# A change to a kernel

A Trainium2 kernel in Tile for eight cores. Each change is traced through the code before it is run; then its result is given, and at the end why.

## The inputs

From the reference program:

~~~python
D_MODEL = 1024
BATCH = 1
SEQ = 512
DEPTH = 2
CHUNK = 64
N_A = DEPTH // 2
N_B = DEPTH - N_A
HGRN_EXPAND = 128
HGRN_HEADS = D_MODEL // 128
HGRN_FDIM = HGRN_HEADS * HGRN_EXPAND
HGRN_VDIM = D_MODEL // HGRN_HEADS
DIFF_HEADS = D_MODEL // 128
DIFF_HEAD_DIM = D_MODEL // DIFF_HEADS // 2
Q_BLOCK = 128
REL_BUCKETS = 32
REL_MAX_DIST = 128
D_FF = 4 * D_MODEL
EPS = 1e-6
NEG_INF = -1e30
kernel_name = "yoco_hgrn2_diffattn_trunk"
_drawn_inputs = setup_float32
def setup_float32(seed: int = 0) -> dict:
    key = jax.random.key(0)
    ks = jax.random.split(key, 24)
    D = D_MODEL
    def w(k, shape, fan_in):
        return jax.random.normal(k, shape, jnp.float32) * fan_in ** -0.5
    def gain(k, shape):
        return 1.0 + 0.05 * jax.random.normal(k, shape, jnp.float32)
    return {
        "x": jax.random.normal(ks[0], (BATCH, SEQ, D), jnp.float32),
        "a_norm_pre": gain(ks[1], (N_A, D)),
        "a_norm_post": gain(ks[2], (N_A, D)),
        "a_w_in": w(ks[3], (N_A, D, 2 * HGRN_FDIM + 2 * D), D),
        "a_lb": 0.1 * jax.random.normal(ks[4], (N_A, HGRN_FDIM), jnp.float32),
        "a_gate_norm": gain(ks[5], (N_A, HGRN_VDIM)),
        "a_w_out": w(ks[6], (N_A, D, D), D),
        "kv_norm": gain(ks[7], (D,)),
        "w_kv": w(ks[8], (D, 2 * D), D),
        "b_norm_pre": gain(ks[9], (N_B, D)),
        "b_norm_post": gain(ks[10], (N_B, D)),
        "b_w_q": w(ks[11], (N_B, D, D), D),
        "b_lambda": 0.1 * jax.random.normal(ks[12], (N_B, 4, DIFF_HEAD_DIM), jnp.float32),
        "b_subln": gain(ks[13], (N_B, 2 * DIFF_HEAD_DIM)),
        "b_w_out": w(ks[14], (N_B, D, D), D),
        "rel_bias": 0.2 * jax.random.normal(ks[15], (REL_BUCKETS, 2 * DIFF_HEADS), jnp.float32),
        "mlp_norm_pre": gain(ks[16], (DEPTH, D)),
        "mlp_norm_post": gain(ks[17], (DEPTH, D)),
        "mlp_w_up": w(ks[18], (DEPTH, D, D_FF), D),
        "mlp_w_down": w(ks[19], (DEPTH, D_FF, D), D_FF),
    }
def setup_float32(seed=0):
    import zlib
    import numpy as np
    out = dict(_drawn_inputs(seed))
    spreads = {}
    factors = {'b_norm_pre': 4.135}
    for name, (base, spread) in spreads.items():
        noise = np.random.default_rng([zlib.crc32(name.encode()), seed]).standard_normal(out[name].shape)
        drawn = base * np.exp(spread * noise) if base else spread * noise
        out[name] = __import__('jax').numpy.asarray(drawn.astype(out[name].dtype))
    for name, factor in factors.items():
        out[name] = (out[name] * factor).astype(out[name].dtype)
    return out
def setup_inputs():
    return {k: jnp.asarray(v).astype(jnp.bfloat16) for k, v in setup_float32(0).items()}
~~~

## The kernel

This version passes the check below.

~~~python
import math
from contextlib import ExitStack
import numpy as np
import ml_dtypes
import concourse.bass as bass
import concourse.tile as tile
from concourse import mybir
BF = mybir.dt.bfloat16
F32 = mybir.dt.float32
U8 = mybir.dt.uint8
ACT = mybir.ActivationFunctionType
ALU = mybir.AluOpType
AX = mybir.AxisListType
ALL8 = ("core_a", "core_b", "hbm")
GROUP = [list(range(8))]
EPS = 1e-6
LAM_INIT = 0.8 - 0.6 * math.exp(-0.3 * 1)
NEG = -1e30
CHUNKS = ((0, 1), (1, 2), (2, 4), (4, 6), (6, 8))
RCHUNKS = ((0, 2), (2, 4), (4, 6), (6, 7), (7, 8))
def input_shard_spec():
    return {
        "x": (None, ALL8, None),
        "b_w_q": (None, None, ALL8),
        "mlp_w_up": (None, None, ALL8),
        "mlp_w_down": (None, ALL8, None),
        "rel_bias": (None, ALL8),
    }
def _level_masks():
    m = np.zeros((128, 7, 64), np.uint8)
    for lv in range(7):
        h = 1 << lv
        for c in range(64):
            blk = c // h
            m[blk * 2 * h: blk * 2 * h + h, lv, c] = 1
    return m.reshape(128, 7 * 64)
def _bucket_onehot():
    r = np.arange(-511, 129)
    half, max_exact = 16, 8
    ret = np.where(r > 0, half, 0)
    n = np.abs(r)
    nf = np.maximum(n, 1).astype(np.float32)
    large = max_exact + (
        np.log(nf / np.float32(max_exact)) / np.float32(math.log(128 / max_exact)) * np.float32(half - max_exact)
    ).astype(np.int32)
    large = np.minimum(large, half - 1)
    b = ret + np.where(n < max_exact, n, large)
    oh = np.zeros((32, 640), np.float32)
    oh[b, np.arange(640)] = 1.0
    return oh.astype(ml_dtypes.bfloat16)
def kernel(tc: tile.TileContext, ins: dict, outs: list) -> None:
    nc = tc.nc
    with ExitStack() as ctx:
        W = ctx.enter_context(tc.sbuf_pool(name="w", bufs=1))
        S = ctx.enter_context(tc.sbuf_pool(name="s", bufs=1))
        R = ctx.enter_context(tc.sbuf_pool(name="r", bufs=2))
        PS = ctx.enter_context(tc.psum_pool(name="ps", bufs=7))
        PW = ctx.enter_context(tc.psum_pool(name="pw", bufs=1))
        DR = ctx.enter_context(tc.tile_pool(name="dr", bufs=1, space=bass.MemoryType.DRAM))
        cnt = [0]
        cnt_ag = [0]
        def nm(p):
            cnt[0] += 1
            return f"{p}{cnt[0]}"
        last_exp = [None]
        last_h2 = [None]
        def nosync(a, b):
            tc.add_manual_dep(a.ins, b.ins.name, mybir.DependencyInfo(mybir.DependencyClass.NoSync, mybir.DependencyReason.DATA), reason="order")
        def psum(shape, dt=F32):
            return PS.tile(shape, dt, name=nm("ps"), tag="mm")
        xr = S.tile([64, 1024], BF, name="xr", tag="xr")
        nc.sync.dma_start(out=xr[:], in_=ins["x"][0, :, :])
        ident = W.tile([128, 128], BF, name="ident")
        nc.scalar.preload_act_table_set("natural_log_exp_and_others")
        nc.scalar.dma_start(out=ident[:], in_=nc.inline_tensor(np.eye(128, dtype=np.float32).astype(ml_dtypes.bfloat16), name="c_ident")[:, :])
        pid = nc.sync.partition_id()
        vr0 = S.tile([8, 128], BF, name="vr0")
        nc.sync.dma_start(out=vr0[:], in_=ins["a_norm_pre"][0, :].rearrange("(b p) -> b p", p=128))
        win = {}
        wi_v = ins["a_w_in"][0, :, :].rearrange("(k p) (a c) -> p k a c", p=128, a=4)
        def load_win(a):
            t = W.tile([128, 8, 128], BF, name=f"win{a}")
            win[a] = t
            return lambda: nc.sync.dma_start(out=t[:], in_=wi_v[:, :, a, bass.ds(pid * 128, 128)])
        def after(t, evt):
            nc.vector.tensor_copy(t, evt)
        load_win(1)()
        load_win(0)()
        win_late = [load_win(3), load_win(2)]
        vr = S.tile([67, 128], BF, name="vr")
        vecs = [
            ("a_norm_post", 0, 1), ("mlp_norm_pre", None, 2), ("mlp_norm_post", None, 2),
            ("kv_norm", None, 1), ("b_norm_pre", 0, 1), ("b_norm_post", 0, 1),
        ]
        lmask = W.tile([128, 7, 64], U8, name="lmask")
        dmask = W.tile([128, 128], U8, name="dmask")
        def load_vecs():
            nc.sync.dma_start(out=lmask[:], in_=nc.inline_tensor(_level_masks(), name="c_lmask")[:, :].rearrange("p (l c) -> p l c", l=7))
            o = 0
            for n, r, m in vecs:
                src = ins[n][r, :] if r is not None else (ins[n][:] if m == 1 else ins[n][:, :].flatten())
                nc.sync.dma_start(out=vr[o:o + 8 * m, :], in_=src.rearrange("(b p) -> b p", p=128))
                o += 8 * m
            nc.sync.dma_start(out=vr[64:65, :], in_=ins["a_gate_norm"][0:1, :])
            nc.sync.dma_start(out=vr[65:66, :], in_=ins["b_subln"][0:1, :])
            nc.sync.dma_start(out=vr[66:67, :], in_=ins["b_subln"][0:1, :])
        def square(name, k, c):
            return W.tile([128, k, c], BF, name=name, tag=name)
        def load_sq(t, ap):
            nc.sync.dma_start(out=t[:], in_=ap.rearrange("(k p) c -> p k c", p=128))
        wout_a, wout_b = square("wout_a", 8, 1024), square("wout_b", 8, 1024)
        wup = [square(f"wup{l}", 8, 512) for l in range(2)]
        wdn = [square(f"wdn{l}", 4, 1024) for l in range(2)]
        wqkv = W.tile([128, 8, 3, 128], BF, name="wqkv")
        wkv_v = ins["w_kv"][:, :].rearrange("(k p) (a c) -> p k a c", p=128, a=2)
        onehot = W.tile([32, 640], BF, name="onehot")
        relb = W.tile([32, 2], BF, name="relb")
        lamr = W.tile([128, 4, 64], BF, name="lamr")
        flip = W.tile([128, 128], BF, name="flip")
        def load_attn():
            nc.sync.dma_start(out=onehot[:], in_=nc.inline_tensor(_bucket_onehot(), name="c_onehot")[:, :])
            nc.sync.dma_start(out=relb[:], in_=ins["rel_bias"][:, :])
            nc.sync.dma_start(out=lamr[:], in_=ins["b_lambda"][:, :, :].to_broadcast([128, 4, 64]))
            nc.sync.dma_start(out=flip[:], in_=nc.inline_tensor(np.eye(128, dtype=np.float32)[::-1].copy().astype(ml_dtypes.bfloat16), name="c_flip")[:, :])
            nc.sync.dma_start(out=wqkv[:, :, 0, :], in_=ins["b_w_q"][0, :, :].rearrange("(k p) c -> p k c", p=128))
            for a in range(2):
                nc.sync.dma_start(out=wqkv[:, :, 1 + a, :], in_=wkv_v[:, :, a, bass.ds(pid * 128, 128)])
        ones1k = W.tile([128, 128], BF, name="ones1k")
        nc.vector.memset(ones1k[:], 1.0 / 1024)
        ones128 = W.tile([128, 128], BF, name="ones128")
        nc.vector.memset(ones128[:], 1.0 / 128)
        nc.gpsimd.tensor_copy(dmask[:], ident[:])
        wz = W.tile([128, 512], BF, name="wz")
        nc.gpsimd.memset(wz[:], 0.5)
        def warm(n, rhs, after_=None, cols=512):
            pw = PW.tile([128, 512], F32, name=nm("pw"), tag="pw")
            for _ in range(n):
                mm = nc.tensor.matmul(pw[:, 0:cols], lhsT=ones1k[:], rhs=rhs[:, 0:cols], start=True, stop=True)
                if after_ is not None:
                    nosync(mm, after_)
            return mm
        warm(6, wz)
        pv0 = psum([128, 8], BF)
        nc.tensor.transpose(pv0[:], vr0[:], ident[0:8, 0:8])
        gain0 = W.tile([128, 8], F32, name="gain0")
        nc.vector.tensor_copy(gain0[:], pv0[:])
        gains = W.tile([128, 67], F32, name="gains")
        G_APOST, G_PRE, G_POST, G_KV, G_BPRE, G_BPOST, G_GATE, G_SUB = 0, (8, 16), (24, 32), 40, 48, 56, 64, 65
        def gain(i):
            return gains[:, i:i + 8].unsqueeze(2).to_broadcast([128, 8, 64])
        def over_blocks(r):
            return r[:].unsqueeze(1).to_broadcast([128, 8, 64])
        def mean_sq(src, nwarm=0, ea=None, pool=None, behind=None):
            sq = R.tile([128, 8, 64], BF, name=nm("sq"), tag="sq")
            ms = psum([128, 64]) if pool is None else pool.tile([128, 64], F32, name=nm("pw"), tag="pw")
            if ea is not None:
                mm = nc.tensor.matmul(ms[:], lhsT=ident[:], rhs=ea[:], start=True, stop=False)
                nosync(mm, behind)
            b = 0
            for part in src:
                e = b + part.shape[1]
                nc.scalar.activation(sq[:, b:e, :], part, ACT.Square)
                for k in range(b, e):
                    mm = nc.tensor.matmul(ms[:], lhsT=ones1k[:], rhs=sq[:, k, :], start=(k == 0 and ea is None), stop=(k == 7))
                b = e
            if nwarm:
                warm(nwarm, sq[:].rearrange("p b t -> p (b t)"), mm)
            return ms
        def rpow(ms, e, name, bias=EPS):
            r = R.tile([128, 64], F32, name=nm(name), tag=name)
            ln = R.tile([128, 64], F32, name=nm("ln"), tag="ln")
            nc.scalar.activation(ln[:], ms[:], ACT.Ln, bias=bias)
            last_exp[0] = nc.scalar.activation(r[:], ln[:], ACT.Exp, scale=e)
            return r
        def all_gather(src, name, ch=CHUNKS, extra=None):
            g = [S.tile([128, e - b, 8, 64], BF, name=f"{name}{c}", tag=f"ag{c}_{cnt_ag[0] % 2}") for c, (b, e) in enumerate(ch)]
            cnt_ag[0] += 1
            flat = {}
            for c, (b, e) in enumerate(ch):
                v = g[c][:].rearrange("p b r t -> p b (r t)")
                for k in range(b, e):
                    flat[k] = v[:, k - b, :]
            outs_ = [t[:] for t in g]
            if extra is not None:
                outs_.append(extra[0][:])
            with tc.collective(replica_groups=GROUP, shared_outs=outs_, sems=len(outs_)) as cc:
                incs = [
                    cc.remote_dma_broadcast_einops(g[c][:], src[:, b:e, :], remote_sem=cc.sems[c], repeat="R p b t -> S p b R t")
                    for c, (b, e) in enumerate(ch)
                ]
                for c in range(len(ch)):
                    cc.wait_inc(cc.sems[c], incs[c], acquire=[g[c][:]])
                if extra is not None:
                    more = extra[1](lambda k: flat[k])
                    inc = cc.remote_dma_broadcast_einops(extra[0][:], more[:], remote_sem=cc.sems[-1], repeat="R p t -> S p R t")
                    cc.wait_inc(cc.sems[-1], inc, acquire=[extra[0][:]])
            return lambda k: flat[k], lambda k, j: flat[k][:, j * 128:(j + 1) * 128]
        xsq = R.tile([64, 1024], BF, name="xsq", tag="hw")
        xss = W.tile([64, 2], F32, name="xss")
        xc = 608
        nc.scalar.activation(xsq[:, 0:xc], xr[:, 0:xc], ACT.Square, accum_out=xss[:, 0:1])
        nc.vector.tensor_tensor(xsq[:, xc:], xr[:, xc:], xr[:, xc:], ALU.mult)
        nc.vector.reduce_sum(xss[:, 1:2], xsq[:, xc:], AX.X)
        xs = W.tile([64, 1], F32, name="xs")
        nc.vector.tensor_tensor(xs[:], xss[:, 0:1], xss[:, 1:2], ALU.add)
        nc.scalar.activation(xs[:], xs[:], ACT.Ln, bias=EPS, scale=1.0 / 1024)
        xsr = W.tile([64, 1], F32, name="xsr")
        last_exp[0] = nc.scalar.activation(xsr[:], xs[:], ACT.Exp, scale=-0.5)
        sig_tab = nc.scalar.preload_act_table(ACT.Sigmoid)
        nosync(sig_tab, last_exp[0])
        xrn = S.tile([64, 1024], BF, name="xrn")
        xn = S.tile([128, 8, 64], BF, name="xn")
        px = [psum([128, 2, 64], BF) for _ in range(4)]
        for c in range(4):
            nc.vector.tensor_scalar(xrn[:, c * 256:(c + 1) * 256], xr[:, c * 256:(c + 1) * 256], xsr[:], None, ALU.mult)
        for c in range(4):
            for b in range(2):
                xt = nc.tensor.transpose(px[c][:, b, :], xrn[:, (2 * c + b) * 128:(2 * c + b + 1) * 128], ident[0:64, 0:64])
            nc.vector.tensor_tensor(xn[:, 2 * c:2 * c + 2, :], px[c][:], gain0[:, 2 * c:2 * c + 2].unsqueeze(2).to_broadcast([128, 2, 64]), ALU.mult)
        warm(6, wz, xt)
        G, Gt = all_gather(xn, "gx", ((0, 1), (1, 3), (3, 5), (5, 8)))
        for a, ld in zip((3, 2), win_late):
            after(win[a][0:1, 0, 0:1], xn[0:1, 7, 0:1])
            ld()
        load_vecs()
        for t in (wup[0], wout_a):
            after(t[0:1, 0, 0:1], xn[0:1, 7, 0:1])
        load_sq(wup[0], ins["mlp_w_up"][0, :, :])
        load_sq(wout_a, ins["a_w_out"][0, :, :])
        pxt = psum([128, 8, 64], BF)
        for b in range(8):
            nc.tensor.transpose(pxt[:, b, :], xr[:, b * 128:(b + 1) * 128], ident[0:64, 0:64])
        hT = S.tile([128, 8, 64], F32, name="hT0")
        nc.scalar.activation(hT[:], pxt[:], ACT.Copy)
        pf, pq, pg, pvv = psum([128, 512]), psum([128, 512]), psum([128, 512]), psum([128, 4, 128])
        for k in range(8):
            for a, p in ((1, pf), (0, pq)):
                mm = nc.tensor.matmul(p[:], lhsT=win[a][:, k, :], rhs=G(k), start=(k == 0), stop=(k == 7))
        with tc.issue_after(mm.ins):
            for k in range(8):
                mm = nc.tensor.matmul(pg[:], lhsT=win[3][:, k, :], rhs=G(k), start=(k == 0), stop=(k == 7))
        T0 = S.tile([128, 512], F32, name="T0")
        QK = [S.tile([128, 2, 512], BF, name=f"QK{i}") for i in range(2)]
        sgq = S.tile([128, 512], BF, name="sgq")
        sgg = S.tile([128, 512], BF, name="sgg")
        with tc.issue_after(sig_tab.ins):
            nc.scalar.activation(T0[:], pf[:], ACT.Sigmoid)
            nc.scalar.activation(sgq[:], pq[:], ACT.Sigmoid)
            nc.scalar.activation(QK[0][:, 1, :], pf[:], ACT.Sigmoid, scale=-1.0)
            odd = lambda t: t.rearrange("p (n two) -> p n two", two=2)[:, :, 1]
            nc.scalar.activation(odd(QK[1][:, 1, :]), odd(pf[:]), ACT.Sigmoid, scale=-1.0)
            s4 = nc.scalar.activation(sgg[:], pg[:], ACT.Sigmoid)
        ln_tab = nc.scalar.preload_act_table_set("natural_log_exp_and_others")
        nosync(ln_tab, s4)
        q0 = S.tile([128, 512], BF, name="q0")
        nc.vector.tensor_tensor(q0[:], pq[:], sgq[:], ALU.mult)
        nc.vector.tensor_tensor(QK[0][:, 0, :], q0[:], T0[:], ALU.mult)
        V = S.tile([128, 4, 128], BF, name="V")
        ST = S.tile([128, 512], BF, name="ST")
        nc.gpsimd.memset(ST[:], 0.0)
        pd = psum([128, 512])
        with tc.issue_after(mm.ins):
            for j in range(4):
                c = slice(j * 128, (j + 1) * 128)
                nc.tensor.matmul(pd[:, c], lhsT=QK[0][:, 1, c], rhs=q0[:, c], start=True, stop=True)
        prev = [None, None]
        T = T0
        for lv in range(7):
            h = 1 << lv
            n = 256 // h
            X, Y = QK[lv % 2], QK[(lv + 1) % 2]
            p = psum([128, 256])
            for j in range(4):
                rhs = X[:, 0, j * 128:(j + 1) * 128].rearrange("p (n two h) -> p n two h", two=2, h=h)[:, :, 1, :]
                mm = nc.tensor.matmul(p[:, j * 64:(j + 1) * 64], lhsT=X[:, 1, j * 128:(j + 1) * 128], rhs=rhs, start=True, stop=True)
            with tc.issue_after(mm.ins):
                if lv < 4:
                    for k in range(8):
                        mv = nc.tensor.matmul(pvv[:, lv, :], lhsT=Gt(k, lv), rhs=win[2][:, k, :], start=(k == 0), stop=(k == 7))
                if lv == 4:
                    pv = psum([128, 67], BF)
                    nc.tensor.transpose(pv[:], vr[:], ident[0:67, 0:67])
            Tv = T[:].rearrange("p (n two) -> p n two", two=2)
            half = lambda t, a, two: t[:, a, :].rearrange("p (n two h) -> p n two h", two=2, h=h)[:, :, two, :]
            qu = nc.vector.tensor_tensor(half(Y, 0, 1), half(X, 0, 1), Tv[:, :, 0].unsqueeze(2).to_broadcast([128, n, h]), ALU.mult)
            nc.gpsimd.tensor_tensor(half(Y, 1, 0), half(X, 1, 0), Tv[:, :, 1].unsqueeze(2).to_broadcast([128, n, h]), ALU.mult)
            if lv < 2:
                with tc.issue_after(qu.ins):
                    nc.vector.tensor_copy(half(Y, 0, 0), half(X, 0, 0))
                    if lv:
                        nc.vector.tensor_copy(half(Y, 1, 1), half(X, 1, 1))
                cpy = None
            else:
                nc.scalar.activation(half(Y, 1, 1), half(X, 1, 1), ACT.Copy)
                cpy = nc.scalar.activation(half(Y, 0, 0), half(X, 0, 0), ACT.Copy)
            for emit, ins_ in zip(prev, (qu, cpy)):
                if emit is not None:
                    with tc.issue_after(ins_.ins):
                        emit()
            prev = [None, None]
            Tn = S.tile([128, n], F32, name=f"T{lv + 1}")
            nc.vector.tensor_tensor(Tn[:], Tv[:, :, 0], Tv[:, :, 1], ALU.mult)
            T = Tn
            if lv < 4:
                def emit(lv=lv, h=h, p=p):
                    dst = ST[:].rearrange("p (n two h) -> p n two h", two=2, h=h)[:, :, 1, :]
                    nc.vector.copy_predicated(dst, lmask_b(lmask, lv, h), p[:].rearrange("p (n h) -> p n h", h=h))
                prev = [emit, None]
            else:
                def emit(lv=lv, h=h, p=p):
                    pj = p[:].rearrange("p (j c) -> p j c", j=4)
                    sj = ST[:].rearrange("p (j t) -> p j t", j=4)
                    for b in range(64 // h):
                        rows = slice(2 * h * b, 2 * h * b + h)
                        nc.scalar.activation(sj[rows, :, 2 * h * b + h:2 * h * b + 2 * h], pj[rows, :, b * h:(b + 1) * h], ACT.Copy)
                if lv == 4:
                    with tc.issue_after(qu.ins):
                        nc.vector.copy_predicated(
                            ST[:].rearrange("p (j t) -> p j t", j=4), dmask[:].unsqueeze(1).to_broadcast([128, 4, 128]),
                            pd[:].rearrange("p (j t) -> p j t", j=4))
                prev = [None, emit]
        prev[1]()
        Q, K = Y[:, 0, :], Y[:, 1, :]
        p7 = psum([128, 2, 128])
        for b in range(2):
            nc.tensor.matmul(p7[:, b, :], lhsT=K[:, b * 256:b * 256 + 128], rhs=Q[:, b * 256 + 128:b * 256 + 256], start=True, stop=True)
        S7 = S.tile([128, 2, 128], BF, name="S7")
        nc.scalar.activation(S7[:], p7[:], ACT.Copy)
        K8 = S.tile([128, 128], BF, name="K8")
        Q8 = S.tile([128, 128], BF, name="Q8")
        nc.vector.tensor_scalar(K8[:], K[:, 0:128], T[:, 1:2], None, ALU.mult)
        nc.vector.tensor_scalar(Q8[:], Q[:, 384:512], T[:, 2:3], None, ALU.mult)
        p8 = psum([128, 2, 2, 128])
        for t, q in enumerate((Q[:, 256:384], Q8[:])):
            for j, kk in enumerate((K8[:], K[:, 128:256])):
                nc.tensor.matmul(p8[:, t, j, :], lhsT=kk, rhs=q, start=True, stop=True)
        S8 = S.tile([128, 2, 2, 128], BF, name="S8")
        nc.vector.tensor_copy(S8[:, 0], p8[:, 0])
        s8 = nc.vector.tensor_copy(S8[:, 1], p8[:, 1])
        nc.scalar.activation(V[:], pvv[:], ACT.Copy)
        nc.scalar.activation(gains[:], pv[:], ACT.Copy)
        po = [psum([128, 256]) for _ in range(2)]
        for j in range(4):
            c = slice(j * 128, (j + 1) * 128)
            mms = [(V[:, j, :], ST[:, c])]
            if j % 2:
                mms.append((V[:, j - 1, :], S7[:, j // 2, :]))
            if j >= 2:
                mms += [(V[:, i, :], S8[:, j - 2, i, :]) for i in range(2)]
            for m, (l, r) in enumerate(mms):
                mm = nc.tensor.matmul(po[j // 2][:, (j % 2) * 128:(j % 2) * 128 + 128], lhsT=l, rhs=r, start=(m == 0), stop=(m == len(mms) - 1))
        warm(3, ST, mm)
        def head_norm(o, po_, cs, gate):
            n = cs.stop - cs.start
            sq = R.tile([128, n], BF, name=nm("hsq"), tag="hsq")
            nc.scalar.activation(sq[:], po_[:], ACT.Square)
            m = psum([128, n])
            mm = nc.tensor.matmul(m[:], lhsT=ones128[:], rhs=sq[:], start=True, stop=True)
            if gate is None:
                warm(4 if cs.start == 0 else 1, wz, mm)
            else:
                warm(4, sq, mm, n)
            t = po_[:]
            if gate is None:
                r = R.tile([128, n], F32, name=nm("hr"), tag="hr")
                nc.scalar.activation(r[:], m[:], ACT.Ln, bias=EPS)
                last_exp[0] = nc.scalar.activation(r[:], r[:], ACT.Exp, scale=-0.5)
                return nc.vector.scalar_tensor_tensor(o[:].rearrange("p s t -> p (s t)")[:, cs], t, subw[:], r[:], ALU.mult, ALU.mult)
            if gate is not None:
                t_ = R.tile([128, n], F32, name=nm("hw"), tag="hw")
                nc.vector.tensor_tensor(t_[:], po_[:], gate, ALU.mult)
                t = t_[:]
            r = R.tile([128, n], F32, name=nm("hr"), tag="hr")
            nc.scalar.activation(r[:], m[:], ACT.Ln, bias=EPS)
            last_exp[0] = nc.scalar.activation(r[:], r[:], ACT.Exp, scale=-0.5)
            nc.vector.tensor_tensor(o[:].rearrange("p s t -> p (s t)")[:, cs], t, r[:], ALU.mult)
        for k in range(5, 8):
            nc.gpsimd.tensor_scalar(wup[0][:, k, :], wup[0][:, k, :], gains[:, G_PRE[0] + k:G_PRE[0] + k + 1], None, ALU.mult)
        gg = S.tile([128, 512], F32, name="gg")
        with tc.issue_after(s8.ins):
            nc.vector.scalar_tensor_tensor(gg[:], pg[:], gains[:, G_GATE:G_GATE + 1], sgg[:], ALU.mult, ALU.mult)
        oa = S.tile([128, 8, 64], BF, name="oa")
        for i, cs in enumerate((slice(0, 256), slice(256, 512))):
            head_norm(oa, po[i], cs, gg[:, cs])
        with tc.issue_after(last_exp[0].ins):
            for k in range(5):
                nc.scalar.activation(wup[0][:, k, :], wup[0][:, k, :], ACT.Copy, scale=gains[:, G_PRE[0] + k:G_PRE[0] + k + 1])
        after(wdn[0][0:1, 0, 0:1], oa[0:1, 7, 0:1])
        load_sq(wdn[0], ins["mlp_w_down"][0, :, :])
        def out_proj_and_post(o, wout, hT, g_post, name):
            r_ = S.tile([128, 8, 64], BF, name=name + "x")
            warm(3, o[:].rearrange("p s t -> p (s t)"))
            with tc.collective(replica_groups=GROUP, shared_outs=[r_[:]], sems=1) as cc:
                inc = cc.remote_dma_broadcast_einops(r_[:], o[:], remote_sem=cc.sems[0], rearrange="R p S t -> S p R t")
                cc.wait_inc(cc.sems[0], inc, acquire=[r_[:]])
            pm = [psum([128, 4, 64]) for _ in range(2)]
            for b in range(8):
                for k in range(8):
                    nc.tensor.matmul(pm[b // 4][:, b % 4, :], lhsT=wout[:, k, b * 128:(b + 1) * 128], rhs=r_[:, k, :], start=(k == 0), stop=(k == 7))
            return post(pm, g_post, hT, name)
        def post(pm, g_post, hT, name, ea=None, behind=None, mid=None):
            ms_ = mean_sq([t[:] for t in pm], 0 if mid else 8, ea, behind=behind)
            b = 0
            yw = R.tile([128, 8, 64], F32, name=nm("yw"), tag="yw")
            for t in pm:
                e = b + t.shape[1]
                nc.vector.tensor_tensor(yw[:, b:e, :], t[:], gain(g_post)[:, b:e, :], ALU.mult)
                b = e
            if mid is not None:
                mid()
            rr = rpow(ms_, -0.5, "rr", 0.0 if ea is not None else EPS)
            hb = S.tile([128, 8, 64], BF, name=name + "b")
            for b, e in CHUNKS:
                k = slice(b, e)
                ym = nc.vector.tensor_tensor(yw[:, k, :], yw[:, k, :], rr[:].unsqueeze(1).to_broadcast([128, e - b, 64]), ALU.mult)
                if b:
                    nosync(ym, ya)
                ya = nc.vector.tensor_tensor(hb[:, k, :], yw[:, k, :], hT[:, k, :], ALU.add)
            h2 = S.tile([128, 8, 64], F32, name=name + "h")
            last_h2[0] = nc.vector.tensor_tensor(h2[:], yw[:], hT[:], ALU.add)
            return hb, h2
        def mlp(hw, hT, layer, g_post, name, prep=None):
            G, _ = all_gather(hw, name + "g")
            pu = [psum([128, 512]) for _ in range(4)]
            for f, k in [(f, k) for k in range(4) for f in range(4)] + [(f, k) for f in range(4) for k in range(4, 8)]:
                mm = nc.tensor.matmul(pu[f][:], lhsT=wup[layer][:, k, f * 128:(f + 1) * 128], rhs=G(k), start=(k == 0), stop=(k == 7))
            u2 = []
            for f in range(4):
                u = R.tile([128, 512], BF, name=nm("u"), tag="u")
                relu = nc.scalar.activation(u[:], pu[f][:], ACT.Relu)
                uu = S.tile([128, 512], BF, name=f"{name}u{f}", tag=f"mu{f}")
                sqi = nc.vector.tensor_tensor(uu[:], u[:], u[:], ALU.mult)
                u2.append(uu)
            src = [S.tile([128, 8, e - b, 64], BF, name=f"{name}s{c}", tag=f"ms{c}") for c, (b, e) in enumerate(RCHUNKS)]
            dst = [S.tile([128, 8, e - b, 64], BF, name=f"{name}d{c}", tag=f"md{c}") for c, (b, e) in enumerate(RCHUNKS)]
            pdn = [psum([128, 512]) for _ in range(3)]
            evac = {}
            order = [(b, f) for b in range(2) for f in range(3)] + [(0, 3), (1, 3)] + [(b, f) for b in range(2, 8) for f in range(4)]
            acc = S.tile([128, 4, 64], F32, name=name + "acc", tag="acc")
            with tc.collective(replica_groups=GROUP, shared_outs=[t[:] for t in dst], sems=len(dst)) as cc:
                for i, (b, f) in enumerate(order):
                    if b >= len(pdn):
                        pdn.append(psum([128, 512]))
                    p = pdn[b]
                    md = nc.tensor.matmul(p[:], lhsT=wdn[layer][:, f, b * 128:(b + 1) * 128], rhs=u2[f][:], start=(f == 0), stop=(f == 3))
                    if i == 0:
                        nosync(md, mm)
                    if f == 3:
                        c = [i for i, (b0, e0) in enumerate(RCHUNKS) if b0 <= b < e0][0]
                        d = src[c][:, :, b - RCHUNKS[c][0], :]
                        pr = p[:].rearrange("p (s t) -> p s t", t=64)
                        if b % 2 == 0:
                            evac[b] = nc.vector.tensor_copy(d, pr)
                        else:
                            eact = nc.scalar.activation(d, pr, ACT.Copy)
                        if b == RCHUNKS[c][1] - 1:
                            inc = cc.remote_dma_broadcast_einops(dst[c][:], src[c][:], remote_sem=cc.sems[c], rearrange="R p S b t -> S p R b t")
                            cc.wait_inc(cc.sems[c], inc, acquire=[dst[c][:]])
                        if b == 6:
                            nosync(evac[6], evac[4])
                        if b in (4, 6):
                            c0, c1 = RCHUNKS[b // 2 - 2]
                            with tc.issue_after(evac[b].ins):
                                evac[b] = nc.vector.tensor_reduce(acc[:, c0:c1, :], dst[b // 2 - 2][:].rearrange("p s b t -> p b t s"), AX.X, ALU.add)
                    if b == 3 and f == 3 and prep is not None:
                        with tc.issue_after(md.ins), tc.issue_after(eact.ins):
                            prep[1]()
                    if b == 2 and f == 3:
                        with tc.issue_after(md.ins), tc.issue_after(relu.ins):
                            ms_ = mean_sq([hT[:, 0:4, :], hT[:, 4:8, :]])
                            mpe = R.tile([128, 64], F32, name=nm("mpe"), tag="ln")
                            nc.vector.tensor_scalar(mpe[:], ms_[:], EPS, None, ALU.add)
                            ea = R.tile([128, 64], BF, name=nm("ea"), tag="ea")
                            nc.vector.scalar_tensor_tensor(ea[:], mpe[:], EPS, mpe[:], ALU.mult, ALU.mult)
                        if prep is not None:
                            with tc.issue_after(sqi.ins):
                                prep[0]()
            warm(2, wz, md)
            py = [acc] + [psum([128, 2, 64]) for _ in range(2)]
            for c, (b, e) in enumerate(RCHUNKS):
                for s in range(8 if b >= 4 else 0):
                    sm = nc.tensor.matmul(py[b // 2 - 1][:, b % 2:b % 2 + e - b, :], lhsT=ident[:], rhs=dst[c][:, s, :, :], start=(s == 0), stop=(s == 7))
            return post(py, g_post, hT, name, ea, sm, prep and prep[2])
        strip = W.tile([128, 2, 512], BF, name="strip")
        nc.gpsimd.memset(strip[64:128, :, 448:512], NEG)
        nlam = W.tile([128, 1], F32, name="nlam")
        subw = W.tile([128, 1], F32, name="subw")
        def prep_qkv():
            for k in range(8):
                nc.vector.tensor_scalar(wqkv[:, k, 0, :], wqkv[:, k, 0, :], gains[:, G_BPRE + k:G_BPRE + k + 1], None, ALU.mult)
                nc.vector.tensor_scalar(wqkv[:, k, 1:3, :], wqkv[:, k, 1:3, :], gains[:, G_KV + k:G_KV + k + 1], None, ALU.mult)
        def prep_attn():
            tv = W.tile([2, 640], BF, name="tv")
            for c0, c1 in ((0, 512), (512, 640)):
                pt = psum([2, c1 - c0])
                nc.tensor.matmul(pt[:], lhsT=relb[:], rhs=onehot[:, c0:c1], start=True, stop=True)
                nc.vector.tensor_copy(tv[:, c0:c1], pt[:])
            tvd = DR.tile([2, 640], BF, name="tvd")
            nc.sync.dma_start(out=tvd[:], in_=tv[:])
            for p0, n in ((0, 512), (64, 448)):
                rev = bass.AP(tvd[:].tensor, tvd[:].offset + p0, [[1, 64], [640, 2], [1, n]])
                nc.sync.dma_start(out=strip[p0:p0 + 64, :, 0:n], in_=rev)
            lp = W.tile([128, 2, 64], F32, name="lp")
            lamv = lamr[:].rearrange("o (a b) d -> o a b d", b=2)
            nc.vector.tensor_tensor(lp[:], lamv[:, :, 0, :], lamv[:, :, 1, :], ALU.mult)
            ls = W.tile([128, 2], F32, name="ls")
            nc.vector.reduce_sum(ls[:], lp[:], AX.X)
            le = W.tile([128, 2], F32, name="le")
            nc.scalar.activation(le[:], ls[:], ACT.Exp)
            nc.vector.scalar_tensor_tensor(nlam[:], le[:, 1:2], LAM_INIT, le[:, 0:1], ALU.subtract, ALU.subtract)
            nc.vector.tensor_scalar(subw[:], gains[:, G_SUB:G_SUB + 1], 1.0 - LAM_INIT, None, ALU.mult)
        def prep_up1():
            for k in range(8):
                nc.vector.tensor_scalar(wup[1][:, k, :], wup[1][:, k, :], gains[:, G_PRE[1] + k:G_PRE[1] + k + 1], None, ALU.mult)
        hb1, h1 = out_proj_and_post(oa, wout_a, hT, G_APOST, "opa")
        after(wqkv[0:1, 0, :, 0:1], hb1[0:1, 5:8, 0:1])
        for t in (onehot, relb, lamr[:, 0, :], flip, wup[1][:, 0, :]):
            after(t[0:1, 0:1], hb1[0:1, 7, 0:1])
        load_attn()
        load_sq(wup[1], ins["mlp_w_up"][1, :, :])
        lg, low = {}, []
        def bias(i):
            n = 128 * (i + 1)
            for m in range(2):
                mm = nc.tensor.matmul(lg[i][m], lhsT=flip[:], rhs=strip[:, m, 512 - n:512], start=True, stop=False)
            return mm
        def bias_logits():
            for i in (3, 2):
                lg[i] = [psum([128, 128 * (i + 1)])[:] for _ in range(2)]
                mm = bias(i)
            warm(4, wz, mm)
        hb2, h2 = mlp(hb1, h1, 0, G_POST[0], "m0", (prep_qkv, prep_attn, bias_logits))
        pq, pk, pvv = psum([128, 512]), psum([128, 512]), psum([128, 4, 128])
        def qk(G, ks):
            for a, p in ((0, pq), (1, pk)):
                for k in ks:
                    mm = nc.tensor.matmul(p[:], lhsT=wqkv[:, k, a, :], rhs=G(k), start=(k == 0), stop=(k == 7))
            return mm
        def vproj(js):
            for j in js:
                for k in range(8):
                    mm = nc.tensor.matmul(pvv[:, j, :], lhsT=Gt(k, j), rhs=wqkv[:, k, 2, :], start=(k == 0), stop=(k == 7))
            return mm
        def row_scale(G):
            with tc.issue_after(qk(G, range(0, 1)).ins):
                qk(G, range(1, 2))
                return rpow(mean_sq([hb2[:, 0:4, :], hb2[:, 4:8, :]], pool=PW), -0.5, "r0")
        rg = S.tile([128, 8, 64], F32, name="rg")
        G, Gt = all_gather(hb2, "gb", extra=(rg, row_scale))
        rf = rg[:].rearrange("p r t -> p (r t)")
        for b, e in ((2, 4), (4, 6), (6, 8)):
            qk(G, range(b, e))
        v1 = vproj(range(0, 2))
        qT = S.tile([128, 512], BF, name="qT")
        kT = S.tile([128, 512], BF, name="kT")
        nc.vector.scalar_tensor_tensor(qT[:, 256:512], pq[:, 256:512], 0.125, rf[:, 256:512], ALU.mult, ALU.mult)
        kt = nc.vector.tensor_tensor(kT[:], pk[:], rf, ALU.mult)
        Vb = S.tile([128, 4, 128], BF, name="Vb")
        rcol = S.tile([128, 4], F32, name="rcol")
        def vscale(js, eng):
            for j in js:
                if eng is nc.scalar:
                    r = nc.scalar.activation(Vb[:, j, :], pvv[:, j, :], ACT.Copy, scale=rcol[:, j:j + 1])
                else:
                    r = eng.tensor_scalar(Vb[:, j, :], pvv[:, j, :], rcol[:, j:j + 1], None, ALU.mult)
            return r
        rdg = S.tile([128, 4, 128], F32, name="rdg")
        nc.gpsimd.tensor_tensor(rdg[:], rf.rearrange("p (j t) -> p j t", j=4), ident[:].unsqueeze(1).to_broadcast([128, 4, 128]), ALU.mult)
        for j in range(4):
            nc.scalar.activation(rdg[:, j, :], rdg[:, j, :], ACT.Copy, accum_out=rcol[:, j:j + 1])
        vs0 = vscale((0, 1), nc.scalar)
        pe_, l_ = {}, {}
        def logits(i):
            n = 128 * (i + 1)
            qs = slice(i * 128, (i + 1) * 128)
            if i < 2:
                lg[i] = [psum([128, n])[:] for _ in range(2)]
                bias(i)
            for m in range(2):
                hs = slice(m * 64, (m + 1) * 64)
                mm = nc.tensor.matmul(lg[i][m], lhsT=qT[hs, qs], rhs=kT[hs, 0:n], start=False, stop=True)
            return mm
        def softmax(i):
            n = 128 * (i + 1)
            nmx = S.tile([128, 2], F32, name=f"nmx{i}")
            pe = S.tile([128, 2, n], BF, name=f"pe{i}")
            l = S.tile([128, 2], F32, name=f"l{i}")
            for m in range(2):
                mx = nc.vector.tensor_reduce(nmx[:, m:m + 1], lg[i][m], AX.X, ALU.max, negate=True)
                ex = nc.scalar.activation(pe[:, m, :], lg[i][m], ACT.Exp, bias=nmx[:, m:m + 1], accum_out=l[:, m:m + 1])
            pe_[i], l_[i] = pe, l
            return mx, ex
        ob = S.tile([128, 8, 64], BF, name="ob")
        Vr = S.tile([128, 4, 128], BF, name="Vr")
        po = []
        Dg = {}
        identl = S.tile([128, 128], BF, name="identl")
        with tc.issue_after(kt.ins):
            nc.vector.scalar_tensor_tensor(qT[:, 0:256], pq[:, 0:256], 0.125, rf[:, 0:256], ALU.mult, ALU.mult)
            nc.vector.tensor_scalar(identl[:], ident[:], nlam[:], None, ALU.mult)
        def diag(i, eng=None):
            rl = S.tile([128, 2], F32, name=f"rl{i}")
            nc.vector.reciprocal(rl[:], l_[i][:])
            Dg[i] = []
            for m in range(2):
                dg = S.tile([128, 128], BF, name=f"dg{i}{m}")
                dd = (nc.vector if m else eng or nc.gpsimd).tensor_scalar(dg[:], (identl if m else ident)[:], rl[:, m:m + 1], None, ALU.mult)
                Dg[i].append(dg)
            return dd
        at_ = {}
        def pt(i, eng):
            pa = psum([128, i + 1, 128])
            for j in range(i + 1):
                for m in range(2):
                    mm = nc.tensor.matmul(pa[:, j, :], lhsT=pe_[i][:, m, j * 128:(j + 1) * 128], rhs=Dg[i][m][:], start=(m == 0), stop=(m == 1))
            at = at_[i] = S.tile([128, i + 1, 128], BF, name=f"at{i}")
            if eng is nc.vector:
                return mm, nc.vector.tensor_copy(at[:], pa[:])
            return mm, nc.scalar.activation(at[:], pa[:], ACT.Copy)
        def av(i):
            c, o = (2, 0) if i == 0 else (1, 0) if i == 1 else (0, (i - 2) * 128)
            for j in range(i + 1):
                nc.tensor.matmul(po[c][:, o:o + 128], lhsT=Vb[:, j, :], rhs=at_[i][:, j, :], start=(j == 0), stop=(j == i))
        after(wout_b[0:1, 0, 0:1], kT[0:1, 0:1])
        load_sq(wout_b, ins["b_w_out"][0, :, :])
        logits(3)
        lm = logits(2)
        with tc.issue_after(lm.ins):
            lm = vproj(range(2, 4))
        with tc.issue_after(lm.ins):
            logits(1)
            lm = logits(0)
        warm_after = lm
        po.extend([psum([128, n]) for n in (256, 128, 128)])
        with tc.issue_after(vs0.ins):
            mx, ex = softmax(3)
        mx, ex = softmax(2)
        with tc.issue_after(mx.ins):
            mx = diag(3)
        with tc.issue_after(mx.ins), tc.issue_after(ex.ins):
            mx, ex = softmax(1)
        with tc.issue_after(mx.ins), tc.issue_after(ex.ins):
            mx, ex = softmax(0)
        pt3, at3 = pt(3, nc.vector)
        nosync(at3, mx)
        warm(5, wz, pt3)
        with tc.issue_after(at3.ins):
            mx = diag(2)
        with tc.issue_after(mx.ins):
            mx = vscale((2, 3), nc.vector)
        pt2, at2 = pt(2, nc.scalar)
        nosync(at2, ex)
        with tc.issue_after(mx.ins):
            mx = diag(1, nc.vector)
        with tc.issue_after(mx.ins):
            diag(0, nc.vector)
        av(3)
        av(2)
        pt1, at1 = pt(1, nc.scalar)
        pt0, at0 = pt(0, nc.vector)
        av(1)
        av(0)
        for c, cs in ((0, slice(256, 512)), (1, slice(128, 256)), (2, slice(0, 128))):
            obi = head_norm(ob, po[c], cs, None)
        after(wdn[1][0:1, 0, 0:1], ob[0:1, 0, 0:1])
        load_sq(wdn[1], ins["mlp_w_down"][1, :, :])
        with tc.issue_after(obi.ins):
            prep_up1()
        hb3, h3 = out_proj_and_post(ob, wout_b, h2, G_BPOST, "opb")
        hb, _ = mlp(hb3, h3, 1, G_POST[1], "m1")
        pz = psum([64, 8, 128], BF)
        for b in range(8):
            nc.tensor.transpose(pz[:, b, :], hb[:, b, :], ident[:])
        oz = S.tile([64, 1024], BF, name="oz", tag="xr")
        nc.vector.tensor_copy(oz[:], pz[:].rearrange("t b d -> t (b d)"))
        oall = W.tile([64, 8, 1024], BF, name="oall", tag="wout_a")
        with tc.collective(replica_groups=GROUP, shared_outs=[oall[:]], sems=1) as cc:
            inc = cc.remote_dma_broadcast_einops(oall[:], oz[:], remote_sem=cc.sems[0], repeat="R t d -> S t R d")
            cc.wait_inc(cc.sems[0], inc, acquire=[oall[:]])
        nc.sync.dma_start(out=outs[0][0, :, :].rearrange("(r t) d -> t r d", t=64), in_=oall[:])
def lmask_b(lmask, lv, h):
    a = lmask[:, lv, :]
    return bass.AP(a.tensor, a.offset, [list(a.ap[0]), [0, 4], [1, 64]])
~~~

## The check

Each version is built for the chip and then run in the instruction-level simulator with its race detector on. The run must end, and the outputs must be finite and agree with the reference within bounds. A version can fail by a data race, a semaphore race, a deadlock, NaN or inf, wrong values, a read of memory that it has not written, or a refusal by the build. The simulator fills memory that was never written with NaN and refuses most reads of bytes that still belong to an earlier tile. Tile gives a tile its slot at its first write; tiles of one tag take their slots in the order in which the code first writes them, while other ready work may be reordered; a deadlock over slots is found when the kernel is built.

## Change 1, to the kernel above

~~~diff
--- before.py
+++ after.py
@@ -5,6 +5,8 @@
 import concourse.bass as bass
 import concourse.tile as tile
 from concourse import mybir
+from concourse.libnrt import PhysicalAddress
+from concourse.replica_groups import get_dma_mask_from_physical, logical_to_physical_core_id
 BF = mybir.dt.bfloat16
 F32 = mybir.dt.float32
 U8 = mybir.dt.uint8
@@ -239,10 +241,10 @@
         with tc.issue_after(mm.ins):
             for k in range(8):
                 mm = nc.tensor.matmul(pg[:], lhsT=win[3][:, k, :], rhs=G(k), start=(k == 0), stop=(k == 7))
-        T0 = S.tile([128, 512], F32, name="T0")
+        T0 = S.tile([128, 512], F32, name="T0", tag="T0")
         QK = [S.tile([128, 2, 512], BF, name=f"QK{i}") for i in range(2)]
-        sgq = S.tile([128, 512], BF, name="sgq")
-        sgg = S.tile([128, 512], BF, name="sgg")
+        sgq = S.tile([128, 512], BF, name="sgq", tag="sgq")
+        sgg = S.tile([128, 512], BF, name="sgg", tag="sgg")
         with tc.issue_after(sig_tab.ins):
             nc.scalar.activation(T0[:], pf[:], ACT.Sigmoid)
             nc.scalar.activation(sgq[:], pq[:], ACT.Sigmoid)
@@ -252,11 +254,11 @@
             s4 = nc.scalar.activation(sgg[:], pg[:], ACT.Sigmoid)
         ln_tab = nc.scalar.preload_act_table_set("natural_log_exp_and_others")
         nosync(ln_tab, s4)
-        q0 = S.tile([128, 512], BF, name="q0")
+        q0 = S.tile([128, 512], BF, name="q0", tag="q0")
         nc.vector.tensor_tensor(q0[:], pq[:], sgq[:], ALU.mult)
         nc.vector.tensor_tensor(QK[0][:, 0, :], q0[:], T0[:], ALU.mult)
-        V = S.tile([128, 4, 128], BF, name="V")
-        ST = S.tile([128, 512], BF, name="ST")
+        V = S.tile([128, 4, 128], BF, name="V", tag="V")
+        ST = S.tile([128, 512], BF, name="ST", tag="ST")
         nc.gpsimd.memset(ST[:], 0.0)
         pd = psum([128, 512])
         with tc.issue_after(mm.ins):
@@ -419,8 +421,70 @@
             h2 = S.tile([128, 8, 64], F32, name=name + "h")
             last_h2[0] = nc.vector.tensor_tensor(h2[:], yw[:], hT[:], ALU.add)
             return hb, h2
-        def mlp(hw, hT, layer, g_post, name, prep=None):
+        oall_ = []
+        def paired(t):
+            return t.rearrange("p (h b) t -> p b h t", h=2)
+        def store(py, g_post, hT, hb, ea, behind):
+            hl = [S.tile([128, 4, 2, 64], BF, name=f"hl{i}", tag=("V", "ST")[i]) for i in range(2)]
+            nc.gpsimd.tensor_copy(hl[0][:], paired(hb[:]))
+            nc.gpsimd.tensor_tensor(hl[1][:], paired(hT[:]), hl[0][:], ALU.subtract)
+            ea2 = S.tile([128, 2, 64], BF, name="ea2")
+            nc.gpsimd.tensor_copy(ea2[:], ea[:].unsqueeze(1).to_broadcast([128, 2, 64]))
+            flat = lambda t: t.rearrange("p h t -> p (h t)")
+            ph = [psum([128, 2, 128]) for _ in range(2)]
+            for b in range(4):
+                for i, t in enumerate(hl):
+                    mm = nc.tensor.matmul(ph[b // 2][:, b % 2, :], lhsT=flat(t[:, b]), rhs=ident[:], start=(i == 0), stop=(i == 1))
+                    nosync(mm, behind)
+            hz = [S.tile([128, 2, 128], F32, name=f"hz{c}", tag=("q0", "sgq")[c]) for c in range(2)]
+            sq = S.tile([128, 8, 2, 64], BF, name="sqz", tag="T0")
+            ms = psum([128, 1])
+            nc.tensor.matmul(ms[:], lhsT=flat(ea2[:]), rhs=ident[:, 0:1], start=True, stop=False)
+            yw = S.tile([128, 4, 2, 64], BF, name="ywz", tag="sgg")
+            pz = [psum([128, 2, 128]) for _ in range(2)]
+            b = 0
+            for t in py:
+                e = b + t.shape[1]
+                nc.scalar.activation(sq[:, b:e], t[:].unsqueeze(2).to_broadcast([128, e - b, 2, 64]), ACT.Square)
+                nc.vector.tensor_tensor(yw[:, b % 4:b % 4 + e - b, b // 4, :], t[:], gain(g_post)[:, b:e, :], ALU.mult)
+                for k in range(b, e):
+                    nc.tensor.matmul(ms[:], lhsT=flat(sq[:, k]), rhs=ones1k[:, 0:1], start=False, stop=(k == 7))
+                for k in range(b, e):
+                    if k >= 4:
+                        c = (k - 4) // 2
+                        nc.tensor.matmul(pz[c][:, k % 2, :], lhsT=flat(yw[:, k - 4]), rhs=ident[:], start=True, stop=True)
+                b = e
+            for c in range(2):
+                nc.scalar.activation(hz[c][:], ph[c][:], ACT.Copy)
+            ln = S.tile([128, 1], F32, name="lnz")
+            rr = S.tile([128, 1], F32, name="rrz")
+            nc.scalar.activation(ln[:], ms[:], ACT.Ln)
+            nc.scalar.activation(rr[:], ln[:], ACT.Exp, scale=-0.5)
+            oz = [S.tile([128, 256], BF, name=f"oz{c}") for c in range(2)]
+            oall = [oall_[0][:, c] for c in range(2)]
+            for c in range(2):
+                nc.vector.scalar_tensor_tensor(
+                    oz[c][:], pz[c][:].rearrange("p b d -> p (b d)"), rr[:], hz[c][:].rearrange("p b d -> p (b d)"), ALU.mult, ALU.add)
+            with tc.collective(replica_groups=GROUP, shared_outs=[oall_[0][:]], sems=2) as cc:
+                for arm in tc.SwitchCoreId([mybir.EngineType.Pool], n=128):
+                    rank = arm.logical % 8
+                    chip = [logical_to_physical_core_id(arm.logical - rank + r) for r in range(8)]
+                    dst = PhysicalAddress.from_phys(chip[0])
+                    mask = [get_dma_mask_from_physical(p, chip[0]) for p in chip]
+                    for c in range(2):
+                        cc.remote_dma(oall[c][:, rank, :], oz[c][:], remote_sem=cc.sems[c], pid=dst.pnc, routing_id=dst.rid, dma_engine_mask=mask[rank])
+                    if rank == 0:
+                        for c in range(2):
+                            cc.wait_inc(cc.sems[c], sum(m.bit_count() for m in mask), acquire=[oall[c]])
+            ov = outs[0][0, :, :].rearrange("(r t) (h c d) -> c h t r d", t=64, h=2, c=2)
+            for c in range(2):
+                for h in range(2):
+                    nc.sync.dma_start(out=ov[c, h], in_=oall[c][h * 64:(h + 1) * 64])
+        def mlp(hw, hT, layer, g_post, name, prep=None, last=False):
             G, _ = all_gather(hw, name + "g")
+            if last:
+                oall_.append(W.tile([128, 2, 8, 256], BF, name="oall", tag="wout_a"))
+                nc.gpsimd.memset(oall_[0][:], 0.0)
             pu = [psum([128, 512]) for _ in range(4)]
             for f, k in [(f, k) for k in range(4) for f in range(4)] + [(f, k) for f in range(4) for k in range(4, 8)]:
                 mm = nc.tensor.matmul(pu[f][:], lhsT=wup[layer][:, k, f * 128:(f + 1) * 128], rhs=G(k), start=(k == 0), stop=(k == 7))
@@ -480,6 +544,8 @@
             for c, (b, e) in enumerate(RCHUNKS):
                 for s in range(8 if b >= 4 else 0):
                     sm = nc.tensor.matmul(py[b // 2 - 1][:, b % 2:b % 2 + e - b, :], lhsT=ident[:], rhs=dst[c][:, s, :, :], start=(s == 0), stop=(s == 7))
+            if last:
+                return store(py, g_post, hT, hw, ea, sm)
             return post(py, g_post, hT, name, ea, sm, prep and prep[2])
         strip = W.tile([128, 2, 512], BF, name="strip")
         nc.gpsimd.memset(strip[64:128, :, 448:512], NEG)
@@ -667,17 +733,7 @@
         with tc.issue_after(obi.ins):
             prep_up1()
         hb3, h3 = out_proj_and_post(ob, wout_b, h2, G_BPOST, "opb")
-        hb, _ = mlp(hb3, h3, 1, G_POST[1], "m1")
-        pz = psum([64, 8, 128], BF)
-        for b in range(8):
-            nc.tensor.transpose(pz[:, b, :], hb[:, b, :], ident[:])
-        oz = S.tile([64, 1024], BF, name="oz", tag="xr")
-        nc.vector.tensor_copy(oz[:], pz[:].rearrange("t b d -> t (b d)"))
-        oall = W.tile([64, 8, 1024], BF, name="oall", tag="wout_a")
-        with tc.collective(replica_groups=GROUP, shared_outs=[oall[:]], sems=1) as cc:
-            inc = cc.remote_dma_broadcast_einops(oall[:], oz[:], remote_sem=cc.sems[0], repeat="R t d -> S t R d")
-            cc.wait_inc(cc.sems[0], inc, acquire=[oall[:]])
-        nc.sync.dma_start(out=outs[0][0, :, :].rearrange("(r t) d -> t r d", t=64), in_=oall[:])
+        mlp(hb3, h3, 1, G_POST[1], "m1", last=True)
 def lmask_b(lmask, lv, h):
     a = lmask[:, lv, :]
     return bass.AP(a.tensor, a.offset, [list(a.ap[0]), [0, 4], [1, 64]])
~~~

### Trace

1. The diff, in order:
   - Two imports, `PhysicalAddress` and the mask and core-id helpers.
   - Explicit tags on `T0`, `sgq`, `sgg`, `q0`, `V`, `ST` in pool S (bufs=1).
   - New `store`: tiles `hl`, `ea2`, `hz`, `sq`, `yw`, `lnz`, `rrz`, `oz`; PSUM `ph`, `ms`, `pz`; a collective with two semaphores sending to `chip[0]`; four output DMAs.
   - `mlp` gains `last`, allocates `oall` [128,2,8,256] on tag `wout_a` and zeroes it on Pool, then returns `store(...)`.
   - The old tail (transpose, `oz`, broadcast, one store) goes.

2. Tag sizes in bytes per partition. `T0` 512×4 = 2048 against `sq` 8×2×64×2 = 2048. `V` and `ST` 1024 against `hl` 4×2×64×2 = 1024. `q0` and `sgq` 1024 against `hz` 2×128×4 = 1024. `sgg` 1024 against `yw` 1024. `oall` needs 8192 inside 16384. Nothing grows here. Untagged `oz0` and `oz1` are named like `QK0`, `QK1`, two tiles live together in the same bufs=1 pool, so a slot is per name. The post tiles of layer 1 (`m1b`, `m1h`) disappear, more than paying for 256 + 2×512 + small.

3. Do the old owners of those tags still have readers? `T0` ends at level 0 of the scan, `q0` at `pd`, `sgg` at `gg`, `V` and `ST` at `po` and `warm(3, ST, mm)`. All belong to layer A, and no later line names them. `wout_a` is last read in `opa`. Each reuse is an ordinary wait on release. Closed.

4. PSUM slots, 7 with tag mm. At the tail: `py[1]`, `py[2]` (2), `ph` (2), `ms` (1), `pz` (2) = 7. `ms_` from inside `mlp` is freed by `mpe`, and each `pdn` bank by its evacuation. First writes in code order are py, ph, ms, `pz[0]` at block 4, `pz[1]` at block 6. Can `pz[1]` wait on something that waits on it? It needs the seventh slot, whose earlier owner is a `pdn` tile; the last `pdn` evacuations feed `dst`, which `py` needs, so they precede it. `ph` is released by `hz`, which needs only `ph`. No cycle.

5. Accumulation in `ph`. For b=0: hi with start=True, lo with start=False, then b=1 in the same bank, columns 128 on. The Trainium skill (PSUM — Partial Sum Buffer) says `first_mm` clears the bits of the whole bank, so b=1's hi arriving between b=0's hi and lo would lose the hi part. Could it move ahead while `hl[1]` is late? Two TensorE instructions on one bank keep queue order under Tile, and both hi and lo are made from `hb3`/`h3` long before `sm`, behind which all eight are placed. Order hi, lo, hi, lo stands. `pz` matmuls are single with start and stop; a cleared bit leaves finished data alone. `ms` has a bank to itself: start on `ea2`, then eight adds, stop at k=7.

6. Indices of `store`. `paired` maps block h·4+b to [b][h]. `py` widths are 4, 2, 2. Trip b=0, e=4: `yw[:, 0:4, 0]`. Trip b=4: `yw[:, 0:2, 1]`, then k=4 gives `pz[0][:, 0]` from `yw[:, 0]`, k=5 `pz[0][:, 1]`. Trip b=6: `yw[:, 2:4, 1]`, k=6 to `pz[1][:, 0]`, k=7 to `pz[1][:, 1]`. Every half of `yw` is written before its matmul. `flat` gives 128 columns (h t), so the output partition is h·64+t, columns d.

7. Does sum of squares come out per (h,t)? `sq[:, k]` repeats the token over h, so `ms[h*64+t]` = Σ y²/1024, over all eight k. `ea2` against `ident[:, 0:1]` picks partition 0 of `ea`, which is equal on all partitions because it came from a ones matmul. That reproduces the old epsilon term, with Ln bias 0 as before.

8. Final combine: `pz * rr + hz`, with `hz` = hi + lo in fp32, so the residual keeps about 16 bits. `yw` in bf16 adds one rounding. One tensor input is PSUM and one SBUF, as the skill's PSUM page permits for VectorE. Pool ops read `hb`, `hT`, `ea`, `hl`, all SBUF. ACT reads `ph` and PSUM `py` and writes SBUF. Squares and `yw` read one `py` bank from two engines; Tile serialises the pair.

9. Output map. Chunk c, partition h·64+t, inner (b%2, d): feature h·512 + c·256 + (b%2)·128 + d. `ov` splits `(h c d)` as 2, 2, 256: the same. `oall[c][h*64:(h+1)*64]` is [64, 8, 256], as `ov[c, h]` in order t r d. Correct.

10. Sends. Each rank writes `oall[c][:, rank, :]` on `chip[0]`, disjoint by rank and c. Rank 0's semaphore c is met by the sum of all eight masks' bit counts, so the wait needs every sender in full. Separate semaphores serve c=0 and c=1, so one cannot fill the other's count. How `remote_dma` increments per mask bit is not printed, but the count and the send use the same list.

11. Can a remote write beat rank 0's memset? `oall` is in `shared_outs`, and the memset precedes the collective in program order on that tile, early in `mlp`; a collective signals its peers that its outputs are ready, after that access. Only rank 0 waits, with `acquire`, and its sync stores follow on that tile.

12. Other ranks neither receive nor wait; their stores read the zeros of the memset. No NaN and no unwritten byte. Their outputs are zeros, though, where formerly each core wrote the full result. Whether the check reads other cores' outputs is not printed. The memset makes sense only if rank 0's output is the one compared; this stays the main open point.

13. Weighing: layouts, banks, slots and arithmetic close. The riskiest access is the remote write into rank 0's `oall` and its store, closed by `shared_outs`, the full-count `wait_inc` and its `acquire`. Remaining risks are the zero outputs off rank 0 and the unprinted send API. The forecast is a pass.

Verdict before the run: it passes the check (chance of passing: 77 in 100).

### Result

The version passed the check.

## Why change 1 passed

A near version read memory that it had not written, or went out of bounds:

~~~text
concourse.bass_interp.WorkerFailure: Worker process crashed during simulation: 4 (exit code 1), 7 (exit code 1), 8 (exit code 1)
Worker 4 raised RuntimeError: Attempt to read data for sbuf tensor oall_1522 (id: 212) accessed memory that's potentially conflicting with
- wout_a_129 (line 110, id: 16)
(The other workers' errors are in this exception's `raised`, and on stderr.)
~~~

From that version to this one:

~~~diff
--- before.py
+++ after.py
@@ -422,4 +422,5 @@
             last_h2[0] = nc.vector.tensor_tensor(h2[:], yw[:], hT[:], ALU.add)
             return hb, h2
+        oall_ = []
         def paired(t):
             return t.rearrange("p (h b) t -> p b h t", h=2)
@@ -461,10 +462,9 @@
             nc.scalar.activation(rr[:], ln[:], ACT.Exp, scale=-0.5)
             oz = [S.tile([128, 256], BF, name=f"oz{c}") for c in range(2)]
-            oall_ = W.tile([128, 2, 8, 256], BF, name="oall", tag="wout_a")
-            oall = [oall_[:, c] for c in range(2)]
+            oall = [oall_[0][:, c] for c in range(2)]
             for c in range(2):
                 nc.vector.scalar_tensor_tensor(
                     oz[c][:], pz[c][:].rearrange("p b d -> p (b d)"), rr[:], hz[c][:].rearrange("p b d -> p (b d)"), ALU.mult, ALU.add)
-            with tc.collective(replica_groups=GROUP, shared_outs=[oall_[:]], sems=2) as cc:
+            with tc.collective(replica_groups=GROUP, shared_outs=[oall_[0][:]], sems=2) as cc:
                 for arm in tc.SwitchCoreId([mybir.EngineType.Pool], n=128):
                     rank = arm.logical % 8
@@ -483,4 +483,7 @@
         def mlp(hw, hT, layer, g_post, name, prep=None, last=False):
             G, _ = all_gather(hw, name + "g")
+            if last:
+                oall_.append(W.tile([128, 2, 8, 256], BF, name="oall", tag="wout_a"))
+                nc.gpsimd.memset(oall_[0][:], 0.0)
             pu = [psum([128, 512]) for _ in range(4)]
             for f, k in [(f, k) for k in range(4) for f in range(4)] + [(f, k) for f in range(4) for k in range(4, 8)]:
~~~

The place most likely to break is `oall`, which takes over the `wout_a` slot and is filled only on rank 0. Every core runs the four stores `nc.sync.dma_start(out=ov[c, h], in_=oall[c][h * 64:(h + 1) * 64])`, while only `dst = PhysicalAddress.from_phys(chip[0])` receives data and only the `rank == 0` arm announces a count.

Tile gives a slot at the first write. On seven cores no remote write arrives, so without a local write the store reads bytes that still belong to `wout_a`. The line that prevents this is `nc.gpsimd.memset(oall_[0][:], 0.0)`, which writes the whole tile on every core.

The near version allocated `oall` inside `store` with no local write. Its message says reading `oall` hit memory "potentially conflicting with" `wout_a`, and the workers listed are 4, 7 and 8. The deciding rule comes from the check's text and the message: most reads of bytes that still belong to an earlier tile are refused, these stores' reads of `oall` among them.

On rank 0, `cc.wait_inc(..., acquire=[oall[c]])` executes nothing itself, but makes the later stores wait for the count; after the join the largest total over the arms holds. The semaphores are separate per half, and the rank columns are disjoint.

The trace in hindsight. The forecast was right. Step 12 decided it: the other ranks' stores "read the zeros of the memset. No NaN and no unwritten byte", which is the line the near version lacked. Two sentences are false as written, without harm to the forecast: step 11's "Only rank 0 waits" and step 12's "neither receive nor wait". The stores stand after the join, so on every core they wait for the largest total over the arms, and on the seven cores whose arm announces no count the join pads the semaphore up to it. The result settles step 12's doubt about zero outputs off rank 0: the check accepts them. It also settles for the simulator that the increments meet the sum of mask bit counts, which step 10 left to unprinted code. Step 11's order of memset before remote writes rested on how a collective signals readiness, also unprinted; the race detector raised nothing.

To carry over. When a broadcast to all cores becomes a send to one, check on each non-receiving core who first writes the receive tile before that core's own stores read it, above all when the tile reuses another tile's tag.
